# A change to a kernel

A Trainium2 kernel in raw Bass. Each change is traced through the code before it is run; then its result is given, and at the end why.

## The reference

~~~python
import math
import jax, jax.numpy as jnp
from jax import lax
import numpy as np
D_MODEL = 2048
BATCH = 1
SEQ = 256
DEPTH = 1
CHUNK = 64
Q_BLOCK = 128
MIX_WIDTH = D_MODEL
MLA_HEADS = 8
MLA_Q_RANK = 512
MLA_KV_RANK = 256
MLA_NOPE_DIM = 128
MLA_ROPE_DIM = 64
MLA_V_DIM = 128
FOX_HEADS = 8
FOX_HEAD_DIM = 128
D_FF = 5632
MACARON_WEIGHT = 0.5
ROPE_THETA = 10000.0
EPS = 1e-6
N_MOD = 9
FOX_WIDTH = FOX_HEADS * FOX_HEAD_DIM
IN_SIZES = (MLA_Q_RANK, MLA_KV_RANK, MLA_ROPE_DIM, FOX_WIDTH, FOX_WIDTH, FOX_WIDTH, FOX_HEADS)
IN_WIDTH = sum(IN_SIZES)
IN_OFFSETS = tuple(int(v) for v in np.cumsum(IN_SIZES)[:-1])
kernel_name = "hybrid_mla_fox_macaron_adaln_block"
def rmsnorm(x, g):
    xf = x.astype(jnp.float32)
    xf = xf * lax.rsqrt(jnp.mean(xf * xf, axis=-1, keepdims=True) + EPS)
    return xf.astype(x.dtype) * g
def modulate(h, shift, scale):
    return h * (1 + scale[:, None, :]) + shift[:, None, :]
def swiglu(h, w_gate, w_up, w_down):
    return (jax.nn.silu(h @ w_gate) * (h @ w_up)) @ w_down
def rotary(x, pos):
    half = x.shape[-1] // 2
    inv = ROPE_THETA ** (-jnp.arange(half, dtype=jnp.float32) / half)
    ang = pos.astype(jnp.float32)[:, None] * inv[None, :]
    cos = jnp.cos(ang)[None, :, None, :].astype(x.dtype)
    sin = jnp.sin(ang)[None, :, None, :].astype(x.dtype)
    x1, x2 = x[..., :half], x[..., half:]
    return jnp.concatenate([x1 * cos - x2 * sin, x1 * sin + x2 * cos], axis=-1)
def blocked_attention(q, k, v, scale, logit_fn):
    S = q.shape[1]
    outs = []
    for i in range(S // Q_BLOCK):
        q0 = i * Q_BLOCK
        kv_len = q0 + Q_BLOCK
        s = jnp.einsum('bqhd,bkhd->bhqk', q[:, q0:kv_len], k[:, :kv_len]).astype(jnp.float32) * scale
        p = jax.nn.softmax(logit_fn(s, q0, kv_len), axis=-1)
        outs.append(jnp.einsum('bhqk,bkhd->bqhd', p.astype(v.dtype), v[:, :kv_len]))
    return jnp.concatenate(outs, axis=1)
def chunk_causal_logits(s, q0, kv_len):
    t = q0 + jnp.arange(Q_BLOCK)
    src = jnp.arange(kv_len)
    mask = (src[None, :] // CHUNK) <= (t[:, None] // CHUNK)
    return jnp.where(mask[None, None], s, -jnp.inf)
def hybrid_mixer(h, pos, w_in, b_forget, g_q_a, w_uq, g_kv_a, w_ukv, w_o):
    B, S, _ = h.shape
    proj = h @ w_in
    q_a, kv_a, k_pe, fq, fk, fv, f_logit = jnp.split(proj, IN_OFFSETS, axis=-1)
    q = (rmsnorm(q_a, g_q_a) @ w_uq).reshape(B, S, MLA_HEADS, MLA_NOPE_DIM + MLA_ROPE_DIM)
    kv = (rmsnorm(kv_a, g_kv_a) @ w_ukv).reshape(B, S, MLA_HEADS, MLA_NOPE_DIM + MLA_V_DIM)
    k_nope, v_mla = kv[..., :MLA_NOPE_DIM], kv[..., MLA_NOPE_DIM:]
    q_mla = jnp.concatenate([q[..., :MLA_NOPE_DIM], rotary(q[..., MLA_NOPE_DIM:], pos)], axis=-1)
    k_rope = rotary(k_pe[:, :, None, :], pos)
    k_mla = jnp.concatenate(
        [k_nope, jnp.broadcast_to(k_rope, (B, S, MLA_HEADS, MLA_ROPE_DIM))], axis=-1)
    o_mla = blocked_attention(q_mla, k_mla, v_mla,
                              1.0 / math.sqrt(MLA_NOPE_DIM + MLA_ROPE_DIM), chunk_causal_logits)
    log_f = jax.nn.log_sigmoid((f_logit + b_forget).astype(jnp.float32))
    cum = jnp.cumsum(log_f, axis=1).transpose(0, 2, 1)
    def fox_logits(s, q0, kv_len):
        bias = cum[:, :, q0:kv_len, None] - cum[:, :, None, :kv_len]
        t = q0 + jnp.arange(Q_BLOCK)
        mask = jnp.arange(kv_len)[None, :] <= t[:, None]
        return jnp.where(mask[None, None], s + bias, -jnp.inf)
    o_fox = blocked_attention(fq.reshape(B, S, FOX_HEADS, FOX_HEAD_DIM),
                              fk.reshape(B, S, FOX_HEADS, FOX_HEAD_DIM),
                              fv.reshape(B, S, FOX_HEADS, FOX_HEAD_DIM),
                              1.0 / math.sqrt(FOX_HEAD_DIM), fox_logits)
    o = jnp.concatenate([o_mla.reshape(B, S, MLA_HEADS * MLA_V_DIM),
                         o_fox.reshape(B, S, FOX_WIDTH)], axis=-1)
    return o @ w_o
def setup_inputs(seed: int = 0) -> dict:
    key = jax.random.key(seed)
    ks = jax.random.split(key, 32)
    f32 = jnp.float32
    L, D = DEPTH, D_MODEL
    def w(k, shape, fan_in, mult=1.0):
        return jax.random.normal(k, shape, f32) * (mult * fan_in ** -0.5)
    def gain(k, dim):
        return 1.0 + 0.05 * jax.random.normal(k, (L, dim), f32)
    return {
        "x": jax.random.normal(ks[0], (BATCH, SEQ, D), f32),
        "c": jax.random.normal(ks[1], (BATCH, D), f32),
        "w_ada": w(ks[2], (L, D, N_MOD * D), D, 0.5),
        "b_ada": 0.02 * jax.random.normal(ks[3], (L, N_MOD * D), f32),
        "g_ffn1_pre": gain(ks[4], D),
        "g_ffn1_post": gain(ks[5], D),
        "w1_gate": w(ks[6], (L, D, D_FF), D),
        "w1_up": w(ks[7], (L, D, D_FF), D),
        "w1_down": w(ks[8], (L, D_FF, D), D_FF),
        "g_mix_pre": gain(ks[9], D),
        "g_mix_post": gain(ks[10], D),
        "w_in": w(ks[11], (L, D, IN_WIDTH), D),
        "b_forget": jax.random.uniform(ks[12], (L, FOX_HEADS), f32, 1.0, 4.0),
        "g_q_a": gain(ks[13], MLA_Q_RANK),
        "w_uq": w(ks[14], (L, MLA_Q_RANK, MLA_HEADS * (MLA_NOPE_DIM + MLA_ROPE_DIM)), MLA_Q_RANK),
        "g_kv_a": gain(ks[15], MLA_KV_RANK),
        "w_ukv": w(ks[16], (L, MLA_KV_RANK, MLA_HEADS * (MLA_NOPE_DIM + MLA_V_DIM)), MLA_KV_RANK),
        "w_o": w(ks[17], (L, MIX_WIDTH, D), MIX_WIDTH),
        "g_ffn2_pre": gain(ks[18], D),
        "g_ffn2_post": gain(ks[19], D),
        "w2_gate": w(ks[20], (L, D, D_FF), D),
        "w2_up": w(ks[21], (L, D, D_FF), D),
        "w2_down": w(ks[22], (L, D_FF, D), D_FF),
    }
def reference(x, c, w_ada, b_ada, g_ffn1_pre, g_ffn1_post, w1_gate, w1_up, w1_down,
              g_mix_pre, g_mix_post, w_in, b_forget, g_q_a, w_uq, g_kv_a, w_ukv, w_o,
              g_ffn2_pre, g_ffn2_post, w2_gate, w2_up, w2_down):
    pos = jnp.arange(x.shape[1])
    cond = jax.nn.silu(c)
    for l in range(DEPTH):
        mod = cond @ w_ada[l] + b_ada[l]
        sh1, sc1, gt1, sh2, sc2, gt2, sh3, sc3, gt3 = jnp.split(mod, N_MOD, axis=-1)
        h = modulate(rmsnorm(x, g_ffn1_pre[l]), sh1, sc1)
        y = rmsnorm(swiglu(h, w1_gate[l], w1_up[l], w1_down[l]), g_ffn1_post[l])
        x = x + MACARON_WEIGHT * gt1[:, None, :] * y
        h = modulate(rmsnorm(x, g_mix_pre[l]), sh2, sc2)
        y = hybrid_mixer(h, pos, w_in[l], b_forget[l], g_q_a[l], w_uq[l], g_kv_a[l], w_ukv[l], w_o[l])
        x = x + gt2[:, None, :] * rmsnorm(y, g_mix_post[l])
        h = modulate(rmsnorm(x, g_ffn2_pre[l]), sh3, sc3)
        y = rmsnorm(swiglu(h, w2_gate[l], w2_up[l], w2_down[l]), g_ffn2_post[l])
        x = x + MACARON_WEIGHT * gt3[:, None, :] * y
    return x
_drawn_inputs = setup_inputs
def setup_inputs(seed=0):
    import zlib
    import numpy as np
    out = dict(_drawn_inputs(seed))
    spreads = {}
    factors = {'g_ffn1_pre': 5.306,
     'g_ffn1_post': 6.992,
     'g_mix_pre': 3.447,
     'g_mix_post': 3.882,
     'g_q_a': 8.0,
     'g_kv_a': 6.447,
     'g_ffn2_pre': 5.647,
     'g_ffn2_post': 8.0}
    for name, (base, spread) in spreads.items():
        noise = np.random.default_rng([zlib.crc32(name.encode()), seed]).standard_normal(out[name].shape)
        drawn = base * np.exp(spread * noise) if base else spread * noise
        out[name] = __import__('jax').numpy.asarray(drawn.astype(out[name].dtype))
    for name, factor in factors.items():
        out[name] = (out[name] * factor).astype(out[name].dtype)
    return out
~~~

## The kernel

This version passes the check below. Parts that the changes do not touch are left out, as marked.

~~~python
from contextlib import ExitStack
import numpy as np
import concourse.bass as bass
from concourse import mybir
F32 = mybir.dt.float32
F32R = mybir.dt.float32r
BF16 = mybir.dt.bfloat16
ALU = mybir.AluOpType
ACT = mybir.ActivationFunctionType
AX_X = mybir.AxisListType.X
P = 128
SEQ = 256
TT = SEQ // P
# ... lines 14 to 30 left out
C_ID, C_TRI, C_ONE = 0, P, 2 * P
C_COS, C_SIN = 3 * P, 3 * P + TT * ROPE // 2
C_ALL = 3 * P + TT * ROPE
# ... lines 34 to 125 left out
def build(nc, A, const, out):
    pl, tp, taken, order = make_plan()
    ctx = ExitStack()
    with ctx:
        def sb(name, shape, dt=F32):
            return ctx.enter_context(nc.sbuf_tensor(name, shape, dt))
        def sem(name):
            return ctx.enter_context(nc.semaphore(name))
        mod = sb("mod", [P, N_MOD * KD])
        a_col = sb("a_col", [P, KD])
        g_col = sb("g_col", [P, KD])
        ada_sum = sb("ada_sum", [P, 2 * DB])
        c_col = sb("c_col", [P, 2, KD])
        ssq = sb("ssq", [P, TT, DB])
        with nc.sbuf_tensor("raw", [P, RING, 2, NB], F32) as raw:
            pass
        w_lo = sb("w_lo", [P, RING, 2, NB], F32R)
        w_hi = sb("w_hi", [P, HI_RING, 2, NB], F32R)
        x = sb("x", [P, TT, D])
        y = sb("y", [P, TT, D])
        s = sb("s", [P, TT, NB])
        acc = sb("acc", [P, 2, NB])
        tmp = sb("tmp", [P, 2, NB])
        h_hi = sb("h_hi", [P, KD, SEQ], F32R)
        h_lo = sb("h_lo", [P, KD, SEQ], F32R)
        with ExitStack() as mix:
            def mx(name, shape, dt=F32):
                return mix.enter_context(nc.sbuf_tensor(name, shape, dt))
            qa_hi = mx("qa_hi", [P, Q_RANK // P, SEQ], F32R)
            qa_lo = mx("qa_lo", [P, Q_RANK // P, SEQ], F32R)
            ka_hi = mx("ka_hi", [P, KV_RANK // P, SEQ], F32R)
            ka_lo = mx("ka_lo", [P, KV_RANK // P, SEQ], F32R)
            fqk = mx("fqk", [P, 2 * HEADS, SEQ])
            fv = mx("fv", [P, TT, HEADS * P])
            v_mla = mx("v_mla", [P, TT, HEADS * DV])
            qnT = mx("qnT", [P, HEADS, SEQ])
            knT = mx("knT", [P, HEADS, SEQ])
            qrT = mx("qrT", [P, HEADS // 2, SEQ])
            krT = mx("krT", [P, 2, SEQ])
            sel = mx("sel", [P, HEADS, P])
            sel_b = mx("sel_b", [P, HEADS, P], BF16)
            lf = mx("lf", [P, TT, P])
            cumT = mx("cumT", [P, SEQ], BF16)
        chunk = SEQ
        with ExitStack() as start:
            start_acc = start.enter_context(nc.sbuf_tensor("start_acc", [P, 2, 2, NB], F32))
            start.enter_context(nc.sbuf_tensor("start_gap", [P, 8 * chunk], F32))
            part = [start.enter_context(nc.sbuf_tensor("part0", [P, OPEN_FF, TT, NB], F32))]
            start_raw = start.enter_context(nc.sbuf_tensor("start_raw", [P, START_RING, 2, NB], F32))
            part.append(start.enter_context(nc.sbuf_tensor("part1", [P, OPEN_FF, TT, NB], F32)))
        hid_hi = sb("hid_hi", [P, FF // P, SEQ], F32R)
        hid_lo = sb("hid_lo", [P, FF // P, SEQ], F32R)
        cst = sb("cst", [P, C_ALL])
        msk = sb("msk", [P, 3, P], BF16)
        col = sb("col", [P, V_ROWS])
        ms = sb("ms", [P, TT])
        inv_ms = sb("inv_ms", [P, TT])
        newton = sb("newton", [P, TT])
        warm = sb("warm", [P, 1])
        rstd = sb("rstd", [P, TT])
        kpe = sb("kpe", [P, 2, TT, 2 * ROPE])
        fz = sb("fz", [P, 5, TT, HEADS])
        nbias = sb("nbias", [P, 2, TT])
        rsum = sb("rsum", [P, 2, TT])
        rinv = sb("rinv", [P, 2, TT])
        ident = cst[:, C_ID:C_ID + P]
        tri = cst[:, C_TRI:C_TRI + P]
        ones = cst[:, C_ONE:C_ONE + P]
        gate_mix = v_mla[:, :, :].rearrange("p t n -> p (t n)")
        q_rope = y[:, :, D - HEADS * ROPE:D]
        gate_ffn = y[:, 1, :]
        prob = y[:, 0, 0:4 * 3 * P].rearrange("p (n k) -> p n k", n=4)
        probT = y[:, 1, 0:2 * 3 * P].rearrange("p (n k) -> p n k", n=2)
        def score_bank(n):
            return pair[1 - n % 4 // 2][:, n % 2, :]
        pair = [ctx.enter_context(nc.psum_tensor(f"pair{i}", [P, TT, NB], F32)) for i in range(2)]
        tps = ctx.enter_context(nc.psum_tensor("tps", [P, 2, NB], F32))
        mps = ctx.enter_context(nc.psum_tensor("mps", [P, 2, NB], F32))
        raw_landed = [sem(f"raw_landed{i}") for i in range(RING)]
        small_landed = sem("small_landed")
        x_landed = sem("x_landed")
        c_landed = sem("c_landed")
        sel_landed = sem("sel_landed")
        sel_ready = sem("sel_ready")
        out_stored = sem("out_stored")
        hi_ready = sem("hi_ready")
        raw_used = sem("raw_used")
        w_used = sem("w_used")
        evac = [sem(f"evac{i}") for i in range(2)]
        t_full = sem("t_full")
        t_taken = {"v": sem("t_taken_v"), "a": sem("t_taken_a")}
        t_hi = sem("t_hi")
        h_ready = sem("h_ready")
        sum_ready = sem("sum_ready")
        mod_ready = sem("mod_ready")
        gate_ready = sem("gate_ready")
        half_used = sem("half_used")
        sq_ready = sem("sq_ready")
        xsq_ready = sem("xsq_ready")
        ms_ready = sem("ms_ready")
        rstd_ready = sem("rstd_ready")
        ref_ready = sem("ref_ready")
        x_ready = sem("x_ready")
        xn_ready = sem("xn_ready")
        xn_ready_a = sem("xn_ready_a")
        cols_full = sem("cols_full")
        setup = sem("setup")
        c_ready = sem("c_ready")
        gain_ready = sem("gain_ready")
        restored = sem("restored")
        turned = sem("turned")
        scaled = {"v": sem("scaled_v"), "a": sem("scaled_a")}
        start_landed = [sem(f"start_landed{i}") for i in range(START_RING)]
        start_used = sem("start_used")
        start_turned = sem("start_turned")
        start_sum = sem("start_sum")
        forget_landed = sem("forget_landed")
        rot_ready = sem("rot_ready")
        fz_v = sem("fz_v")
        fz_a = sem("fz_a")
        cum_full = sem("cum_full")
        cum_ready = sem("cum_ready")
        score_full = sem("score_full")
        nbias_ready = sem("nbias_ready")
        exp_ready = sem("exp_ready")
        prob_ready = sem("prob_ready")
        o_full = sem("o_full")
        ohi_ready = sem("ohi_ready")
        o_ready = sem("o_ready")
        SMALL = 16 * 6
        doubled = [pl["win"][1].r_of(u) for u in range(8)]
        doubled += [b.r_of(u) for b in pl["uq"] + pl["ukv"] for u in range(b.nw)]
# ... lines 258 to 262 left out
        N_X0, N_Y1, N_X1, N_QA, N_KV, N_YM, N_XM, N_Y2 = 0, 1, 3, 4, 5, 6, 8, 9
        SQ = {N_Y1: 0, N_QA: 8, N_KV: 10, N_YM: 12, N_Y2: 20}
        XSQ = {N_X0: 0, N_X1: 4, N_XM: 8}
# ... lines 266 to 305 left out
        def _(sp):
# ... lines 307 to 361 left out
            for f, gu, down in (("1", "gu1", "down1"), ("2", "gu2", "down2")):
# ... lines 363 to 404 left out
                four = (slice(0, 4), slice(4, 8))
                load_heads(pl["uq"][0], by_head(A["w_uq"], QK, slice(0, HEADS), NOPE, QK))
                for n, heads in enumerate(four):
                    load_heads(pl["uq"][1 + n], by_head(A["w_uq"], QK, heads, 0, NOPE))
                for n, heads in enumerate(four):
                    load_heads(pl["ukv"][n], by_head(A["w_ukv"], NOPE + DV, heads, 0, NOPE))
                for n, heads in enumerate(four):
                    load_heads(pl["ukv"][2 + n], by_head(A["w_ukv"], NOPE + DV, heads, NOPE, NOPE + DV))
                def rows_of_wo(at):
                    rows = unit_of(A["w_o"], NB, at)
                    return lambda u: rows((u + 4) % 8)
                for n, b in enumerate(pl["wo"]):
                    stream(b, rows_of_wo(n * NB))
            for n in range(4):
                t, c = n // 2, slice(n % 2 * XB, (n % 2 + 1) * XB)
                sp.wait_ge(x_ready, 4 * 2 + n + 1)
                sp.dma_start(out[t * P:(t + 1) * P, c], x[:, t, c]).then_inc(out_stored, 16)
            sp.wait_ge(out_stored, 16 * 4)
        @block.scalar
        def _(act):
            def hi_unit(b, u, i=0, per=0, per_w=0, n=NB):
                r, w = b.r_of(u), b.w + u
                act.wait_ge(raw_landed[r % RING], landed(r, i, per))
                if per or w >= HI_RING:
                    act.wait_ge(w_used, plus(w - HI_RING + 1, i, per_w))
                nc.scalar.activation(w_hi[:, w % HI_RING, :, 0:n], raw[:, r % RING, :, 0:n], ACT.Copy).then_inc(hi_ready, 1)
            def square_x(k, n):
                t, c = n // 2, slice(n % 2 * XB, (n % 2 + 1) * XB)
                if k == N_X0:
                    act.wait_ge(x_landed, 16 * TT)
                else:
                    act.wait_ge(x_ready, 4 * {N_X1: 0, N_XM: 1}[k] + n + 1)
                act.drain()
# ... lines 438 to 444 stand in the diff
                    c = slice(h * NB, (h + 1) * NB)
                    for t in tiles:
                        nc.scalar.activation(y[:, t, c], x[:, t, c], ACT.Copy,
# ... lines 448 to 454 stand in the diff
                                     ACT.Copy).then_inc(t_hi, 1)
            def hi_mod(name, cp, dst):
                act.wait_ge(t_taken["v"], taken[tp[name] + cp][1])
                hi_piece(cp, dst)
            def modulate(name, h0, v, b):
                for cp in range(8):
                    act_piece(cp, name, h0, v)
                    if cp in (2, 3, 5, 7):
                        hi_unit(b, {2: 3, 3: 4, 5: 5, 7: 6}[cp])
                hi_unit(b, 7)
            def act_piece(cp, name, h0, v):
                if cp % 2:
                    if cp > 1:
                        act.wait_ge(h_ready, h0 + cp - 1)
                    act.wait_ge(*piece_full(name, cp))
                    for c in range(2):
                        k, half = 2 * cp + c, slice(c * SEQ, (c + 1) * SEQ)
                        ins = nc.scalar.activation(tmp[:, cp % 2, half], piece_bank(name, cp)[:, half], ACT.Identity,
                                                   bias=mod[:, v * KD + k:v * KD + k + 1], scale=a_col[:, k:k + 1])
                    ins.then_inc(piece_scaled(name, cp)[0], 1)
                act.wait_ge(*piece_scaled(name, cp))
                hi_piece(cp, h_hi)
            def modulate_piece(cp, h0, v):
                t0 = tp["mod1"]
                if cp > 1:
                    act.wait_ge(h_ready, h0 + cp - 1)
                act.wait_ge(t_full, t0 + cp + 1)
                act.wait_ge(gain_ready, cp // 2 + 1)
                for c in range(2):
                    k, half = 2 * cp + c, slice(c * SEQ, (c + 1) * SEQ)
                    ins = nc.scalar.activation(tmp[:, cp % 2, half], tps[:, (t0 + cp) % 2, half], ACT.Identity,
                                               bias=mod[:, v * KD + k:v * KD + k + 1], scale=a_col[:, k:k + 1])
                ins.then_inc(t_taken["a"], 1)
                act.wait_ge(t_taken["a"], taken[t0 + cp][1])
                hi_piece(cp, h_hi)
            def silu(b, i=0, per_w=0, per_g=0, t_prev=None, per_t=0, w=8):
                act.wait_ge(w_used, plus(b.w + w, i, per_w))
                if t_prev is not None:
                    act.wait_ge(t_full, plus(t_prev, i, per_t))
                for t in range(TT):
                    ins = nc.scalar.activation(s[:, t, :], pair[b.g % 2][:, t, :], ACT.Silu)
                ins.then_inc(evac[b.g % 2], 1)
            def hi_hid(t0, c0, i=0, per_t=0):
                for k in range(2):
                    act.wait_ge(t_full, plus(t0 + k + 1, i, per_t))
                    nc.scalar.activation(hid_hi[:, bass.ds(c0 + 2 * k, 2), :],
                                         tps[:, (t0 + k) % 2, :].rearrange("p (c t) -> p c t", c=2),
                                         ACT.Copy).then_inc(t_hi, 1)
            def gate_row(dst, t0, j0, n):
                for j in range(n):
                    act.wait_ge(t_full, t0 + j + 1)
                    nc.scalar.activation(dst[:, (j0 + j) * NB:(j0 + j + 1) * NB], tps[:, (t0 + j) % 2, :],
                                         ACT.Copy).then_inc(t_taken["a"], 1)
            def square_y(b, k, blk):
                act.wait_ge(w_used, b.w_end)
                act.drain()
                for t in range(TT):
                    nc.scalar.activation(s[:, t, :], pair[b.g % 2][:, t, :], ACT.Square,
                                         accum_out=ssq[:, t, blk:blk + 1]).then_inc(sq_ready, 1)
            def branch_end(b, k_y, half, k_x=None, following=None):
                warm_root()
                for t in range(TT):
                    if t == 0:
                        act.wait_ge(half_used, half)
                    else:
                        act.wait_ge(w_used, b.w_end)
                    act.drain()
                    nc.scalar.activation(s[:, t, :], pair[b.g % 2][:, t, :], ACT.Square,
                                         accum_out=ssq[:, t, DB - 1:DB]).then_inc(sq_ready, 1)
                    root(k_y + t, slice(t, t + 1))
                    if k_x is not None and t == 0:
                        hi_unit(following, 0)
                        hi_unit(following, 1)
                        square_x(k_x, 0)
                if k_x is not None:
                    square_x(k_x, 1)
                    hi_unit(following, 2)
                    square_x(k_x, 2)
                    square_x(k_x, 3)
                    root(k_x)
            act.dma_start(c_col[:, 0, :], A["c"].rearrange("o (p j) -> (o p) j", j=KD)).then_inc(c_landed, 16)
            act.dma_start(cst[:], const["cst"]).then_inc(small_landed, 16)
            act.dma_start(y[:, 0, 2 * P:4 * P], const["masks"]).then_inc(small_landed, 16)
            act.dma_start(y[:, 0, 0:P], A["b_ada"].rearrange("(r c) -> r c", c=P)[0:P, :]).then_inc(small_landed, 16)
            act.dma_start(y[0:N_MOD * KD - P, 0, P:2 * P],
                          A["b_ada"].rearrange("(r c) -> r c", c=P)[P:, :]).then_inc(small_landed, 16)
            act.dma_start(y[N_MOD * KD - P:G_QA - P, 0, P:2 * P], const["gains"]).then_inc(small_landed, 16)
            act.dma_start(y[G_QA - P:V_ROWS - P, 0, P:2 * P], const["gains_a"]).then_inc(small_landed, 16)
            act.dma_start(fz[:, 0, 0, :], A["b_forget"].rearrange("(o h) -> o h", o=1).to_broadcast([P, HEADS])).then_inc(forget_landed, 16)
            act.wait_ge(c_landed, 16)
            nc.scalar.activation(c_col[:, 1, :], c_col[:, 0, :], ACT.Silu).then_inc(c_ready, 1)
            for n in range(4):
                square_x(N_X0, n)
            root(N_X0)
            act.wait_ge(cols_full, 1)
            normalise(N_X0, (0, 1))
            def start_hi(w):
                b, u = start_weight(w)
                hi_unit(b, u)
            def put_back(v):
                act.drain()
                for t in range(TT):
                    ins = nc.scalar.activation(pair[v % 2][:, t, :], partial(v)[:, t, :], ACT.Copy)
                ins.then_inc(restored, 1)
            start_hi(0)
            modulate_piece(0, HR["ffn1"], 0)
            start_hi(1)
            modulate_piece(1, HR["ffn1"], 0)
            start_hi(2)
            start_hi(3)
            for v in range(4 * OPEN):
                turn, at = v // OPEN, v % OPEN
                if v < 4 * OPEN - 2:
                    start_hi(2 * v + 4)
                    start_hi(2 * v + 5)
                if turn < 3:
                    act.wait_ge(w_used, 2 * v + 2)
                    for t in range(TT):
                        ins = nc.scalar.activation(partial(v)[:, t, :], pair[v % 2][:, t, :], ACT.Copy)
                    ins.then_inc(evac[v % 2], 1)
                elif at % 2 == 0:
                    t0 = tp["hid1"] + at
                    if at:
                        hi_hid(t0 - 2, (at // 2 - 1) * 4)
                    silu(pl["gu1"][at // 2], t_prev=t0 if at else None, w=2)
                elif v < 4 * OPEN - 2:
# ... lines 581 to 586 left out
            for f, gu, down in (("1", "gu1", "down1"), ("2", "gu2", "down2")):
# ... lines 588 to 609 left out
                k_y = N_Y1 if f == "1" else N_Y2
                for n, b in enumerate(pl[down]):
                    for u in range(22):
                        if n == 0 and u < 2:
                            continue
                        if u == 4 and n:
                            square_y(pl[down][n - 1], k_y, n - 1)
                        hi_unit(b, u)
                if f == "2":
                    branch_end(pl[down][-1], k_y, 3)
                    break
                win = pl["win"]
                branch_end(pl[down][-1], k_y, 1, N_X1, win[0])
# ... lines 623 to 629 left out
                def heads_of(dst, n):
                    return lambda t: dst[:, 4 * n + 2 * t:4 * n + 2 * t + 2, :].rearrange("p h t -> p (h t)")
                def small_squares(b, n):
                    act.wait_ge(w_used, b.w_end)
                    act.drain()
                    for t in range(TT):
                        nc.scalar.activation(s[:, t, 0:n], pair[b.g % 2][:, t, 0:n], ACT.Square,
                                             accum_out=ssq[:, t, 0:1]).then_inc(sq_ready, 1)
                for n in range(1, 8):
                    for u in range(8):
                        if (n, u) in ((2, 3), (2, 5)):
                            hi_mod("qa", u // 4, qa_hi)
                        if (n, u) == (3, 3):
                            hi_mod("kv", 0, ka_hi)
                        if (n, u) == (4, 2):
                            act.wait_ge(fz_v, 1)
                            nc.scalar.activation(fz[:, 3], fz[:, 2], ACT.Exp, scale=-1.0).then_inc(fz_a, 1)
                        if (n, u) == (5, 1):
                            act.wait_ge(fz_v, 2)
                            nc.scalar.activation(fz[:, 4], fz[:, 3], ACT.Ln).then_inc(fz_a, 1)
                        if (n, u) == (6, 1):
                            act.wait_ge(sel_landed, 16 * 4)
                            nc.scalar.activation(sel_b[:], sel[:], ACT.Copy, scale=-FOX_SCALE).then_inc(sel_ready, 1)
                        if u == 4:
                            if n == 1:
                                small_squares(win[0], Q_RANK)
                            elif n == 2:
                                small_squares(win[1], KV_RANK)
                            elif n <= 6:
                                stage(win[n - 1], heads_of(fqk, n - 3), -FOX_SCALE if n <= 4 else 1.0)
                            else:
                                stage(win[6], lambda t: fv[:, t, 0:NB])
                        if u == 6 and n <= 2:
                            root(N_QA if n == 1 else N_KV)
                        hi_unit(win[n], u, n=KV_RANK + ROPE + HEADS if n == 1 else NB)
                uq, ukv, wo = pl["uq"], pl["ukv"], pl["wo"]
                hi_unit(uq[0], 0)
                hi_unit(uq[0], 1)
                hi_unit(uq[1], 0)
                hi_unit(uq[1], 1)
                stage(win[7], lambda t: fv[:, t, NB:2 * NB])
                hi_unit(uq[2], 0)
                hi_unit(uq[2], 1)
                stage(uq[0], lambda t: q_rope[:, t, :], -MLA_SCALE)
                hi_unit(ukv[0], 0)
                hi_unit(ukv[1], 0)
                stage(uq[1], heads_of(qnT, 0), -MLA_SCALE)
                hi_unit(ukv[2], 0)
                hi_unit(ukv[3], 0)
                stage(uq[2], heads_of(qnT, 1), -MLA_SCALE)
                for n in range(2):
                    stage(ukv[n], heads_of(knT, n))
                for n in range(2):
                    stage(ukv[2 + n], lambda t: v_mla[:, t, n * NB:(n + 1) * NB])
                for n in range(1, N_ATT + 6):
                    m = n - 6
                    if m >= 0:
                        act.wait_ge(o_full, m + 1)
                        nc.scalar.activation(h_hi[:, (m + HEADS) % N_ATT, :], mps[:, m % 2, 0:SEQ],
                                             ACT.Copy).then_inc(ohi_ready, 1)
                    m = n - 1
                    if m < N_ATT:
                        bank = score_bank(m)
                        act.wait_ge(nbias_ready, m + 1)
                        if m >= 2:
                            act.wait_ge(prob_ready, m - 1)
# ... lines 696 to 723 left out
        def _(dve):
# ... lines 725 to 729 left out
            def ada_unit(b, n, a, i=0, per=0):
                r, q, (_, j0) = b.r + n, b.slot_of(a), b.quarter(a)
                if j0:
                    dve.drain()
                dve.wait_ge(raw_landed[r % RING], landed(r, i, per))
                for k in range(2):
                    j = 2 * j0 + k
                    total = acc[:, q, :]
                    if k:
                        dve.drain()
                    if j == 0:
                        ins = nc.vector.tensor_scalar(total, raw[:, r % RING, k, :], c_col[:, 1, j:j + 1],
                                                      None, ALU.mult)
                    else:
                        ins = nc.vector.scalar_tensor_tensor(total, raw[:, r % RING, k, :], c_col[:, 1, j:j + 1],
                                                             total, ALU.mult, ALU.add)
                ins.then_inc(raw_used, 1)
            def start_ada(n):
# ... lines 748 to 750 left out
                if j == 0:
                    ins = nc.vector.tensor_scalar(total, tile, c_col[:, 1, 0:1], None, ALU.mult)
                else:
                    dve.drain()
                    ins = nc.vector.scalar_tensor_tensor(total, tile, c_col[:, 1, j:j + 1], total, ALU.mult, ALU.add)
# ... lines 756 to 759 left out
                for at in range(a, z):
                    kind, u = b.seq[at]
                    if kind == "A":
                        ada_unit(b, at, u, i, per)
                        continue
                    if before is not None:
                        before(u)
                    if tasks and u in tasks:
                        tasks[u]()
                    lo_unit(b, u, i, per, per_w, n)
            def mod_columns(b, i=0, per_q=0):
                k, c0 = DB * len(b.sums), plus(DB * b.sums[0], i, DB * per_q)
                dve.wait_ge(sum_ready, plus(b.m + 1, i, int(per_q > 0)))
                for j in range(len(b.sums)):
                    nc.vector.tensor_reduce(ada_sum[:, j * DB:(j + 1) * DB],
                                            mps[:, j, :].rearrange("p (c k) -> p c k", c=DB), AX_X, ALU.add)
                dve.drain()
                nc.vector.tensor_tensor(mod[:, bass.ds(c0, k)], ada_sum[:, 0:k], col[:, bass.ds(c0, k)],
                                        ALU.add).then_inc(mod_ready, 1)
            def power(k, width, columns, t=slice(0, TT)):
                if k in XSQ:
                    dve.wait_ge(xsq_ready, XSQ[k] + TT * columns)
                else:
                    n = k if k in SQ else k - 1
                    dve.wait_ge(sq_ready, SQ[n] + TT * (columns - 1) + t.stop)
                if columns > 1:
                    nc.vector.tensor_reduce(ms[:, t], ssq[:, t, 0:columns], AX_X, ALU.add)
                    dve.drain()
                    nc.vector.tensor_scalar(ms[:, t], ms[:, t], 1.0 / width, EPS, ALU.mult, ALU.add)
# ... lines 789 to 795 stand in the diff
                nc.vector.scalar_tensor_tensor(v, r, -0.5, r, ALU.mult, ALU.mult)
                dve.drain()
                nc.vector.tensor_tensor(v, v, m, ALU.mult)
                dve.drain()
                nc.vector.scalar_tensor_tensor(r, v, 1.5, r, ALU.add, ALU.mult).then_inc(ref_ready, 1)
                dve.drain()
            def normalise_tile0(h):
                c = slice(h * NB, (h + 1) * NB)
                nc.vector.tensor_scalar(y[:, 0, c], x[:, 0, c], rstd[:, 0:1], None, ALU.mult).then_inc(xn_ready, 1)
            def lo_piece(th, cp, dst_hi, dst_lo):
                dve.wait_ge(t_hi, TH[th] + cp + 1)
                nc.vector.tensor_tensor(dst_lo[:, 2 * cp:2 * cp + 2, :],
                                        tmp[:, cp % 2, :].rearrange("p (c t) -> p c t", c=2),
                                        dst_hi[:, 2 * cp:2 * cp + 2, :], ALU.subtract).then_inc(h_ready, 1)
            def scale_piece(t0, cp, gain, shift):
                dve.drain()
                dve.wait_ge(t_full, t0 + cp + 1)
                for c in range(2):
                    k, half = 2 * cp + c, slice(c * SEQ, (c + 1) * SEQ)
                    out, bank = tmp[:, cp % 2, half], tps[:, (t0 + cp) % 2, half]
                    if shift is None:
                        ins = nc.vector.tensor_scalar(out, bank, gain[:, k:k + 1], None, ALU.mult)
                    else:
                        ins = nc.vector.tensor_scalar(out, bank, gain[:, k:k + 1], shift[:, k:k + 1],
                                                      ALU.mult, ALU.add)
                ins.then_inc(t_taken["v"], 1)
            def modulate(name, shift, b):
                def scale(cp):
                    dve.drain()
                    dve.wait_ge(*piece_full(name, cp))
                    for c in range(2):
                        k, half = 2 * cp + c, slice(c * SEQ, (c + 1) * SEQ)
                        ins = nc.vector.tensor_scalar(tmp[:, cp % 2, half], piece_bank(name, cp)[:, half],
                                                      a_col[:, k:k + 1], shift[:, k:k + 1], ALU.mult, ALU.add)
# ... lines 830 to 856 left out
            def gain_columns(v, pre):
                nc.vector.scalar_tensor_tensor(a_col[:], mod[:, (v + 1) * KD:(v + 2) * KD], 1.0,
                                               col[:, pre:pre + KD], ALU.add, ALU.mult)
                dve.drain()
                return mod[:, v * KD:(v + 1) * KD]
            def gate_columns(v, post, weight):
                nc.vector.scalar_tensor_tensor(g_col[:], mod[:, v * KD:(v + 1) * KD], weight,
                                               col[:, post:post + KD], ALU.mult, ALU.mult).then_inc(gate_ready, 1)
            def hidden(b, i=0, per_w=0, per_g=0):
# ... lines 866 to 868 left out
                for t in range(TT):
                    ins = nc.vector.tensor_tensor(s[:, t, :], s[:, t, :], pair[g % 2][:, t, :], ALU.mult)
# ... lines 871 to 878 left out
            def evac_y(b, k, blk, gate, gate_fill, tiles=range(TT)):
                dve.wait_ge(t_taken["a"], taken[gate_fill][1])
                c = slice(blk * NB, (blk + 1) * NB)
                for t in tiles:
                    dve.wait_ge(sq_ready, SQ[k] + 2 * blk + t + 1)
                    ins = nc.vector.tensor_tensor(y[:, t, c], pair[b.g % 2][:, t, :], gate[:, c], ALU.mult)
                if t == TT - 1:
                    ins.then_inc(evac[b.g % 2], 1)
            def branch_end(b, k, gate, gate_fill, following=None):
                dve.wait_ge(t_taken["a"], taken[gate_fill][1])
                last = slice((DB - 1) * NB, DB * NB)
                for t in range(TT):
                    of_t = slice(t, t + 1)
                    power(k + t, D, DB, of_t)
                    ins = nc.vector.tensor_tensor(y[:, t, last], pair[b.g % 2][:, t, :], gate[:, last], ALU.mult)
# ... lines 894 to 896 left out
                    for h in range(2):
                        c = slice(h * XB, (h + 1) * XB)
                        nc.vector.scalar_tensor_tensor(x[:, t, c], y[:, t, c], rstd[:, of_t], x[:, t, c],
                                                       ALU.mult, ALU.add).then_inc(x_ready, 1)
# ... lines 901 to 904 left out
            def small_tiles():
                dve.wait_ge(small_landed, SMALL)
                nc.vector.tensor_copy(msk[:, 0, :], ident)
                nc.vector.tensor_scalar(msk[:, 1:3, :], y[:, 0, 2 * P:4 * P].rearrange("p (m q) -> p m q", m=2),
                                        -1.0, None, ALU.mult)
# ... lines 910 to 912 left out
            for n in range(KD):
# ... lines 914 to 917 left out
                if n == 9:
                    power(N_X0, D, 2)
                if n == 11:
                    refine(N_X0)
                start_ada(n)
            def quarter_columns(e):
                dve.wait_ge(start_sum, e + 1)
                k = slice(DB * e, DB * (e + 1))
                of = lambda v: v[:, 0:2 * KD].rearrange("p (v k) -> p v k", v=2)[:, :, k]
                nc.vector.tensor_tensor(of(mod), mps[:, 0, :].rearrange("p (v k n) -> p v k n", v=2, k=DB)[:, :, :, 0], of(col), ALU.add)
                dve.drain()
                nc.vector.scalar_tensor_tensor(a_col[:, k], mod[:, KD:2 * KD][:, k], 1.0,
                                               col[:, G_PRE["ffn1"]:G_PRE["ffn1"] + KD][:, k],
                                               ALU.add, ALU.mult).then_inc(gain_ready, 1)
                dve.drain()
# ... lines 933 to 954 left out
            for f, gu, down in (("1", "gu1", "down1"), ("2", "gu2", "down2")):
# ... lines 956 to 972 left out
                dve.drain()
# ... lines 974 to 980 left out
                k_y = N_Y1 if f == "1" else N_Y2
                fills = [tp["gate" + f] + j for j in range(DB)]
                for n, b in enumerate(pl[down]):
                    def last_down(n=n):
                        if n:
                            evac_y(pl[down][n - 1], k_y, n - 1, gate_ffn, fills[n - 1])
# ... lines 987 to 989 left out
                if f == "2":
                    branch_end(pl[down][-1], k_y, gate_ffn, fills[-1])
                    break
                mod_columns(pl[down][-1])
                dve.drain()
                shift = gain_columns(3, G_PRE["mix"])
                branch_end(pl[down][-1], k_y, gate_ffn, fills[-1], pl["win"][0])
# ... lines 997 to 1000 left out
                def take_qa():
                    b = win[0]
                    refine(N_QA)
                    for t in range(TT):
                        ins = nc.vector.tensor_scalar(y[:, t, 0:Q_RANK], pair[b.g % 2][:, t, :], rstd[:, t:t + 1],
                                                      None, ALU.mult)
                    ins.then_inc(evac[b.g % 2], 1)
                def take_kv():
# ... lines 1009 to 1012 left out
                    nc.vector.tensor_tensor(fz[:, 1], bank[:, :, KV_RANK + ROPE:KV_RANK + ROPE + HEADS],
                                            fz[:, 0, 0:1, :].to_broadcast([P, TT, HEADS]), ALU.add)
                    refine(N_KV)
                    for t in range(TT):
                        ins = nc.vector.tensor_scalar(y[:, t, Q_RANK:Q_RANK + KV_RANK], bank[:, t, 0:KV_RANK],
                                                      rstd[:, t:t + 1], None, ALU.mult)
                    ins.then_inc(evac[b.g % 2], 1)
                    dve.drain()
                    nc.vector.scalar_tensor_tensor(fz[:, 2], fz[:, 1], -1.0, fz[:, 1], ALU.mult,
                                                   ALU.max).then_inc(fz_v, 1)
                def rotate(x1, x2, o1, o2, cos, sin, shape):
                    dve.drain()
# ... lines 1025 to 1027 left out
                    for k, (u, v) in enumerate(((x1, cos), (x2, sin), (x1, sin), (x2, cos))):
                        nc.vector.tensor_tensor(part[k], u, v, ALU.mult)
                    dve.drain()
                    nc.vector.tensor_tensor(o1, part[0], part[1], ALU.subtract)
                    return nc.vector.tensor_tensor(o2, part[2], part[3], ALU.add)
                half = ROPE // 2
                cos = cst[:, C_COS:C_COS + TT * half].rearrange("p (t e) -> p t e", t=TT)
                sin = cst[:, C_SIN:C_SIN + TT * half].rearrange("p (t e) -> p t e", t=TT)
# ... lines 1036 to 1041 left out
                def before_unit(n, u):
                    if u == 3 and win[n - 1].sums:
                        mod_columns(win[n - 1])
                    if u == 2 and n == 4:
                        dve.wait_ge(t_full, tp["kpe"] + 1)
                        for k, rows in enumerate((slice(0, ROPE), slice(ROPE, P))):
# ... lines 1048 to 1050 left out
                    if (n, u) == (1, 5):
                        power(N_QA, Q_RANK, 1)
# ... lines 1053 to 1059 left out
                    if (n, u) == (2, 5):
                        power(N_KV, KV_RANK, 1)
# ... lines 1062 to 1069 left out
                    if (n, u) == (3, 5):
                        rotate(kpe[:, 0, :, 0:half], kpe[:, 0, :, half:ROPE], kpe[:, 1, :, 0:half], kpe[:, 1, :, half:ROPE],
                               cos, sin, [P, TT, half])
                        dve.drain()
# ... lines 1074 to 1079 left out
                    if (n, u) == (4, 5):
                        dve.wait_ge(fz_a, 1)
                        nc.vector.tensor_scalar(fz[:, 3], fz[:, 3], 1.0, None, ALU.add).then_inc(fz_v, 1)
# ... lines 1083 to 1088 left out
                    if (n, u) == (6, 3):
# ... lines 1090 to 1092 left out
                        dve.drain()
                        nc.vector.tensor_copy(cumT[:], whole)
                        dve.drain()
                        nc.vector.tensor_tensor(left, whole, cumT[:], ALU.subtract)
                        dve.drain()
                        nc.vector.tensor_copy(cumT[32:64, :], left[32:64, :])
                        nc.vector.tensor_copy(cumT[64:96, :], left[64:96, :])
                        dve.drain()
# ... lines 1101 to 1125 left out
                for n in range(N_ATT + 6):
# ... lines 1127 to 1136 left out
                    if 0 <= m < N_ATT:
                        dve.wait_ge(exp_ready, m + 1)
                        nc.vector.reciprocal(rinv[:, m % 2, :], rsum[:, m % 2, :])
                        dve.drain()
                        for t in range(TT):
                            k0, k1 = (0, P) if t == 0 else (P, 3 * P)
                            ins = nc.vector.tensor_scalar(prob[:, m % 4, k0:k1], prob[:, m % 4, k0:k1],
                                                          rinv[:, m % 2, t:t + 1], None, ALU.mult)
# ... lines 1145 to 1166 left out
        def _(pe):
# ... lines 1168 to 1183 left out
            def turned_unit(b, u, rhs_hi, rhs_lo, k0, g, first, last):
                w, r = b.w + u, b.r_of(u)
                pe.wait_ge(raw_used, r + 1)
                for kk in range(2):
                    hi, lo = rhs_hi[:, k0 + kk, :], rhs_lo[:, k0 + kk, :]
                    for c in range(NB // P):
                        o = pair[g % 2][:, c // 2, c % 2 * SEQ:(c % 2 + 1) * SEQ]
                        at = slice(c * P, (c + 1) * P)
# ... lines 1192 to 1245 left out
            def start_tile(tile, j, first, last):
                column = ones[:, 0:1] if j is None else c_col[:, 1, j:j + 1]
                for k in range(2 * DB):
                    c = slice((k % 4) * P, (k % 4 + 1) * P)
# ... lines 1250 to 1264 left out
            def sum_columns(b, i=0, per=0, per_m=0):
# ... lines 1266 to 1268 left out
                for k in range(DB * len(b.sums)):
                    c = slice((k % 4) * P, (k % 4 + 1) * P)
# ... lines 1271 to 1294 left out
            nc.tensor.transpose(mps[:, 1, P:V_ROWS], y[0:rest, 0, P:2 * P], cst[0:rest, 0:rest]).then_inc(cols_full, 1)
# ... lines 1296 to 1324 left out
            for f, gu, down in (("1", "gu1", "down1"), ("2", "gu2", "down2")):
# ... lines 1326 to 1414 left out
                def scores(n):
# ... lines 1416 to 1418 left out
                    for t in range(TT):
                        q = slice(t * P, (t + 1) * P)
                        keys = slice(0, (t + 1) * P)
# ... lines 1422 to 1485 left out
def constants():
    j = np.arange(P)
    cst = np.zeros((P, C_ALL), np.float32)
    cst[:, C_ID:C_ID + P] = np.eye(P)
    cst[:, C_TRI:C_TRI + P] = j[:, None] <= j[None, :]
    cst[:, C_ONE:C_ONE + P] = 1.0
# ... lines 1492 to 1497 left out
    for at, f in ((C_COS, np.cos), (C_SIN, np.sin)):
        v = f(ang.astype(np.float32)).astype(np.float32).reshape(TT, P, half)
        cst[:, at:at + TT * half] = v.transpose(1, 0, 2).reshape(P, TT * half)
# ... lines 1501 to 1503 left out
    return cst, masks, sel.reshape(P, HEADS * P)
def kernel(**inputs):
# ... lines 1506 to 1518 left out
    cst, masks, sel = constants()
    const = {
        "gains": given("gains", rows(["g_ffn1_pre", "g_ffn1_post", "g_mix_pre", "g_mix_post", "g_ffn2_pre", "g_ffn2_post"])),
        "gains_a": given("gains_a", rows(["g_q_a", "g_kv_a"])),
        "cst": given("cst", cst),
# ... lines 1524 to 1530 left out
~~~

## The check

Each version is built for the chip and then run in the instruction-level simulator with its race detector on. The run must end, and the outputs must be finite and agree with the reference within bounds. A version can fail by a data race, a semaphore race, a deadlock, NaN or inf, wrong values, a read of memory that it has not written, or a refusal by the build. The simulator fills memory that was never written with NaN and refuses most reads of bytes that still belong to an earlier tile.

## Change 1, to the kernel above

~~~diff
--- before.py
+++ after.py
@@ -438,7 +438,7 @@
                 nc.scalar.activation((tmp if n % 2 else s)[:, :, :].rearrange("p a b -> p (a b)"), x[:, t, c],
                                      ACT.Square, accum_out=ssq[:, t, n % 2:n % 2 + 1]).then_inc(xsq_ready, 1)
             def warm_root():
-                nc.scalar.activation(warm[:], cst[:, C_ONE:C_ONE + 1], ACT.Sqrt)
+                nc.scalar.activation(warm[:], cst[:, C_ONE:C_ONE + 1], ACT.Abs_reciprocal_sqrt)
             def normalise(k, tiles=(1,)):
                 act.wait_ge(ref_ready, k + 1)
                 for h in range(DB):
@@ -448,7 +448,7 @@
                                              scale=rstd[:, t:t + 1]).then_inc(xn_ready_a if t else xn_ready, 1)
             def root(k, t=slice(0, TT)):
                 act.wait_ge(ms_ready, k + 1)
-                nc.scalar.activation(rstd[:, t], inv_ms[:, t], ACT.Sqrt).then_inc(rstd_ready, 1)
+                nc.scalar.activation(rstd[:, t], ms[:, t], ACT.Abs_reciprocal_sqrt).then_inc(rstd_ready, 1)
             def hi_piece(cp, dst):
                 nc.scalar.activation(dst[:, 2 * cp:2 * cp + 2, :],
                                      tmp[:, cp % 2, :].rearrange("p (c t) -> p c t", c=2),
@@ -789,7 +789,7 @@
                 else:
                     nc.vector.tensor_scalar(ms[:, t], ssq[:, t, 0], 1.0 / width, EPS, ALU.mult, ALU.add)
                 dve.drain()
-                nc.vector.reciprocal(inv_ms[:, t], ms[:, t]).then_inc(ms_ready, 1)
+                nc.vector.tensor_copy(inv_ms[:, t], ms[:, t]).then_inc(ms_ready, 1)
             def refine(k, t=slice(0, TT)):
                 dve.wait_ge(rstd_ready, k + 1)
                 r, v, m = rstd[:, t], newton[:, t], ms[:, t]
~~~

### Trace

1. The hunks.
   - Hunk 1, `warm_root`: the function changes from `Sqrt` to `Abs_reciprocal_sqrt`. It reads `cst[:, C_ONE:C_ONE + 1]`, writes `warm`, and has no semaphore.
   - Hunk 2, `root`: the function changes, and the input moves from `inv_ms[:, t]` to `ms[:, t]`. The output `rstd[:, t]` and `rstd_ready` stay.
   - Hunk 3, end of `power`: `reciprocal` becomes `tensor_copy` from `ms[:, t]` to `inv_ms[:, t]`, with the same `ms_ready` increment.

2. Hunk 1. Does the warm-up feed anything? `warm = sb("warm", [P, 1])` has no printed reader. Its input is the ones block, set by `cst[:, C_ONE:C_ONE + 1 ...]` data loaded under `small_landed`. The first printed `warm_root()` call is in `branch_end`, long after the opening. The value is 1/sqrt(1) = 1, which is finite. The read and write spans match the old ones, so this hunk adds no new access.

3. Hunk 2, arithmetic. Before: sqrt(1/ms). After: 1/sqrt(|ms|). `power` forms `ms = sum / width + EPS`, a sum of squares plus 1e-6, so it is positive and the absolute value changes nothing. With ms = 4 both forms give 0.5. If only one of hunks 2 and 3 had moved, the result would be sqrt(ms), but `root` now reads `ms` directly. The value is right.

4. Is the seed accurate enough? `refine` computes v = -0.5·r·r, then v·m, then r·(v + 1.5), with `m = ms[:, t]`. This is one Newton step for 1/sqrt(m), and it still takes `ms`, not `inv_ms`. A relative seed error e becomes about 1.5·e²; an e of 1e-4 leaves 1.5e-8. The correction therefore serves the new seed as it served the old.

5. Is the function legal? The Trainium skill's ScalarE page names `Rsqrt` and `Reciprocal` as members with known accuracy issues, and does not say anything of `Abs_reciprocal_sqrt`. Operands are fp32 SBUF `[P, 1]` or `[P, 2]`, legal for ScalarE. Whether the builder and simulator accept this member is not settled by any printed line; it remains a residual risk.

6. Moved read: is `ms` complete when ScalarE sees `ms_ready`? The increment now sits on the copy, whereas the bytes read were written by the earlier `tensor_scalar(ms[:, t], ...)`. Between them stands `dve.drain()`. The order is: write ms, drain, copy with `.then_inc(ms_ready, 1)`, then ScalarE's `act.wait_ge(ms_ready, k + 1)`. The Trainium skill's PSUM page states that drain waits for the engine to go idle and that an engine-attached increment fires on completion. This closes the read-after-write, for both the one-column and several-column branches.

7. New write-after-read: can VectorE overwrite `ms` while `root` still reads it?
   - First trip, N_X0 = 0: `power(N_X0, D, 2)` at n = 9 and `refine(N_X0)` at n = 11. The refine waits `rstd_ready >= 1`, incremented by the very activation that reads `ms`.
   - Middle, N_QA = 4: `power(N_QA, Q_RANK, 1)` at (1, 5), ScalarE's root at u = 6, and `take_qa` calls `refine(N_QA)` waiting for 5. `power(N_KV, ...)` comes at (2, 5) and `refine(N_KV)` in `take_kv`, waiting for 6. The task placement is left out.
   - `branch_end`: k = 1 with t = 0 writes column 0, and k = 2 with t = 1 writes column 1. The columns are disjoint. Lines 894 to 896, where the refine would stand, and 901 to 904 are left out. `x` is updated with `rstd[:, of_t]` right after the first gap.
   - Any refinement of k must read its own `ms` before a later power replaces that column, and its `dve.wait_ge(rstd_ready, k + 1)` covers ScalarE's read. No printed line writes `ms` between a power and its refine. The suspicion closes as far as printed lines reach.

8. Concurrent access: during `root`, VectorE may read `ms` in the copy or in `refine`. Both are reads. `refine` writes `newton` and `rstd` only, after its wait. No conflict arises.

9. Hunk 3. `tensor_copy` of fp32 `[P, TT]` or `[P, 1]`, SBUF to SBUF, is legal on VectorE. Its source is drained. `inv_ms` has no remaining printed reader, so that buffer's cross-engine hazard disappears. `ms_ready` still rises once per power and `rstd_ready` once per root, so every k + 1 threshold is unchanged and no deadlock arises.

10. Coverage of the slice: `root(k_y + t, slice(t, t + 1))` matches `power(k + t, D, DB, of_t)`. `root(N_X0)` and `root(k_x)` use both columns; `power(N_X0, D, 2)` writes both. No unwritten column is read on the printed paths.

11. Weighing. The riskiest new access is ScalarE's read of `ms`. It is closed forward by the `dve.drain()` before the incrementing copy, and backward by `dve.wait_ge(rstd_ready, k + 1)` in `refine`. The remaining doubt is support for the function itself, in the build or the simulator. The forecast is a pass.

Verdict before the run: it passes the check (chance of passing: 79 in 100).

### Result

The version passed the check.

## Why change 1 passed

A near version produced NaN or inf:

~~~text
NonfiniteError: newton has 256 nonfinite elements, 100%
~~~

From that version to this one (the hunks that bear on the fault; 8 others are left out):

~~~diff
--- before.py
+++ after.py
@@ -441,4 +447,7 @@
                         nc.scalar.activation(y[:, t, c], x[:, t, c], ACT.Copy,
                                              scale=rstd[:, t:t + 1]).then_inc(xn_ready_a if t else xn_ready, 1)
+            def root(k, t=slice(0, TT)):
+                act.wait_ge(ms_ready, k + 1)
+                nc.scalar.activation(rstd[:, t], ms[:, t], ACT.Abs_reciprocal_sqrt).then_inc(rstd_ready, 1)
             def hi_piece(cp, dst):
                 nc.scalar.activation(dst[:, 2 * cp:2 * cp + 2, :],
@@ -775,7 +790,7 @@
                     nc.vector.tensor_scalar(ms[:, t], ssq[:, t, 0], 1.0 / width, EPS, ALU.mult, ALU.add)
                 dve.drain()
-                nc.vector.tensor_scalar(rstd[:, t], ms[:, t], 0.0, -0.5, ALU.add, ALU.mult)
-                dve.drain()
+                nc.vector.tensor_copy(inv_ms[:, t], ms[:, t]).then_inc(ms_ready, 1)
             def refine(k, t=slice(0, TT)):
+                dve.wait_ge(rstd_ready, k + 1)
                 r, v, m = rstd[:, t], newton[:, t], ms[:, t]
                 nc.vector.scalar_tensor_tensor(v, r, -0.5, r, ALU.mult, ALU.mult)
~~~

`rstd` needs a seed close enough to 1/sqrt(ms) for the single printed Newton step. Here `root` reads `ms` with `ACT.Abs_reciprocal_sqrt`, and `power` makes `ms` positive by adding `EPS`. The moved read is safe: `dve.drain()` precedes the copy that raises `ms_ready`, and `dve.wait_ge(rstd_ready, k + 1)` holds `refine` until the root is done.

The near version seeded `rstd` with `(ms + 0.0) * -0.5`, negative and growing with `ms`. Printed `refine` computes `v = -0.5*r*r*m`, then `r*(v + 1.5)`. At m = 1 it gives -0.6875 instead of 1, still finite. For large m, v is about -0.125·m³ and r about 0.0625·m⁴. Each wrong scale feeds `x` and later mean squares, so a later m can overflow fp32 in `newton`.

The message's 256 elements are all of `[P, TT]`, 128 × 2. It names no k, so which normalisation overflowed is likely a later one, not shown. The deciding rule, that the Newton step needs a near seed, comes from the code's arithmetic. The differing lines are the seed `tensor_scalar` and the `root` that replaces it.

The trace in hindsight. Steps 3 and 4 decided it: the new seed is 1/sqrt(ms), and one step refines it; steps 6 and 7 order the moved read. Step 3 is false in "If only one of hunks 2 and 3 had moved, the result would be sqrt(ms)": that holds for hunk 3 alone, while hunk 2 alone reads `ms` and already gives 1/sqrt(ms); its conclusion for the full change stands. Step 8 is false in "during `root`, VectorE may read `ms` in the copy or in `refine`": the copy completes before `ms_ready` releases `root`, and `refine` waits for `rstd_ready >= k + 1`, which `root` raises on completion. Neither read overlaps; its conclusion of no conflict stands. The result settles step 5's doubt for the build and simulator only; accuracy on the chip is not run. Step 7 rested partly on left-out lines in `branch_end` and the task placement.

To carry over. When the seed of a Newton reciprocal root is replaced, compute the seed and the refined value for a small and a large mean square. Then check that the moved input is complete when ScalarE sees the signal, and not rewritten before the refine has waited for the root.
